# A change to a kernel

A Trainium2 kernel in Tile. Each change is traced through the code before it is run; then its result is given, and at the end why.

## The inputs

From the reference program:

~~~python
D_MODEL = 1024
BATCH = 1
SEQ = 1024
DEPTH = 1
DEC_BATCH = 8
DEC_SEQ = 1
PAST_LEN = 8192
PAGE_SIZE = 128
D_SSM = D_MODEL // 2
GROUP = 16
N_GROUPS = D_SSM // GROUP
P_STATE = 64
D_CONV = D_MODEL // 2
CONV_W = 31
D_FF = -(-8 * D_MODEL // (3 * 256)) * 256
D_IN = D_SSM + 2 * D_CONV + 2 * D_MODEL
DT_MIN = 1e-3
DT_MAX = 1e-1
EPS = 1e-6
kernel_name = "s5_conformer_gated_hybrid_step"
_first_inputs = setup_inputs
_narrow_inputs = setup_inputs
~~~

The reference program's inputs, by name, type and shape:

~~~text
x_prompt: float32 [1, 1024, 1024]
x_sample: float32 [8, 1, 1024]
state_ssm_re: float32 [1, 8, 32, 64]
state_ssm_im: float32 [1, 8, 32, 64]
state_conv: float32 [1, 8, 30, 512]
g_mix: float32 [1, 1024]
w_in: float32 [1, 1024, 3584]
ssm_a_re: float32 [1, 32, 64]
ssm_a_im: float32 [1, 32, 64]
ssm_log_dt: float32 [1, 32]
ssm_b_re: float32 [1, 32, 64, 16]
ssm_b_im: float32 [1, 32, 64, 16]
ssm_c_re: float32 [1, 32, 16, 64]
ssm_c_im: float32 [1, 32, 16, 64]
ssm_d: float32 [1, 512]
w_glu: float32 [1, 512, 2048]
conv_w: float32 [1, 31, 512]
conv_b: float32 [1, 512]
conv_ln_g: float32 [1, 512]
conv_ln_b: float32 [1, 512]
w_pw: float32 [1, 512, 1024]
w_out: float32 [1, 1024, 1024]
g_ffn: float32 [1, 1024]
w_ff_in: float32 [1, 1024, 5632]
w_ff_out: float32 [1, 2816, 1024]
g_final: float32 [1024]
~~~

## The kernel

This version passes the check below. Parts that the changes do not touch are left out, as marked.

~~~python
from contextlib import ExitStack
import concourse.bass as bass
import concourse.tile as tile
from concourse import mybir
from concourse.masks import make_identity
from concourse._compat import with_exitstack
F32 = mybir.dt.float32
F32R = mybir.dt.float32r
I32 = mybir.dt.int32
AF = mybir.ActivationFunctionType
ALU = mybir.AluOpType
MUL, ADD, SUB, MAXI, MINI = ALU.mult, ALU.add, ALU.subtract, ALU.max, ALU.min
P = 128
D = 1024
G = 32
NS = 64
TOK = 1032
MAGIC = 12582912.0
SIN_C = (-0.1666666716337204, 0.00833333283662796, -0.00019841086759697646,
         2.7536436846276047e-06, -2.4079518823327817e-08)
EXP_C = (1.0, 0.5, 0.1666666716337204, 0.04166635125875473, 0.008333282545208931,
         0.0013941391371190548, 0.0001990792661672458)
TWO_PI = (6.28125, 0.0019354820251464844, -1.7484555314695172e-07)
LN2 = (0.693145751953125, 1.428606765330187e-06)
PI = 3.1415927410125732
GELU_A = 1.5957691216057308
GELU_B = 0.07135481627159509
class S5:
    def __init__(self, tc, pool, ps, ins, ident, zi, zd):
        self.tc, self.nc, self.sp, self.ps = tc, tc.nc, pool, ps
        self.ident, self.zi, self.zd = ident, zi, zd
        self.tp = self.bp = None
        (self.sre, self.sim, self.a_re, self.a_im, self.log_dt, self.b_re, self.b_im,
         self.c_re, self.c_im, self.d) = ins
    def t(self, shape, name, tag=None, bufs=1, dt=F32):
        if name[0] == "~":
            return self.tp.tile(shape, dt, name=name[1:], tag=name[1:], bufs=bufs)
        return (self.sp if self.bp is None else self.bp).tile(shape, dt, name=name, tag=tag or name, bufs=bufs)
    def exp(self, out, x, n):
        V = self.nc.vector
# ... lines 41 to 55 left out
    def cmul(self, o_re, o_im, ar, ai, br, bi, shape):
        V = self.nc.vector
# ... lines 58 to 71 left out
    def load_a(self, dma):
        self.an = self.t([G, 2, 2, NS], "~an")
        self.ldt = self.t([P, G], "~ldt")
        dma.dma_start(self.ldt, self.log_dt[0:1, :].to_broadcast([P, G]))
        for i, a in enumerate((self.a_re, self.a_im)):
            dma.dma_start(self.an[:, i], a[0][:, None, :].to_broadcast([G, 2, NS]))
    def load_b(self, dma):
        self.cn = []
        for i, c in enumerate((self.c_re, self.c_im)):
            t = self.t([P, 4, 2, NS], "~cn", bufs=2)
            src = c[0].rearrange("(q g) c p -> (g c) q p", q=4)
            for r in range(2):
                dma.dma_start(t[:, :, r], src)
            self.cn.append(t)
        self.B = []
        for i, b in enumerate((self.b_re, self.b_im)):
            t = self.t([P, G, 16], f"B{i}")
            dma.dma_start(t[0:64], b[0].rearrange("g p c -> p g c"))
            dma.dma_start(t[64:128], t[0:64])
            self.B.append(t)
        self.dn = self.t([16, 512], "dn")
        dma.dma_start(self.dn, self.d[0:1, :].to_broadcast([16, 512]))
# ... lines 94 to 96 left out
    def prep(self):
        nc, V, A, T = self.nc, self.nc.vector, self.nc.scalar, self.nc.tensor
        ident = self.ident
        ps = self.ps.tile([P, 512], F32, name="pa", tag="ms")
# ... lines 101 to 104 left out
        are, aim = aa[:, 0], aa[:, 1]
# ... lines 106 to 147 left out
        pw = self.t([P, 2, 9, G], "pw")
        nc.gpsimd.memset(pw[:, 0, 0], 1.0)
        nc.gpsimd.memset(pw[:, 1, 0], 0.0)
        for k in range(4):
            for r in range(2):
# ... lines 153 to 175 left out
        for i in range(8):
            nc.gpsimd.tensor_copy(pr[:, :, i], pw[:, :, 7 - i])
        qq = self.t([P, 2, 8, G], "~qq")
        qb = [q2[:, r:r + 1].to_broadcast([P, 8, G]) for r in range(2)]
        self.cmul(qq[:, 0], qq[:, 1], pr[:, 0], pr[:, 1], qb[0], qb[1], [8, G])
        self.C1 = self.t([P, 8, G], "C1")
        self.C2 = self.t([P, 8, G], "C2")
        A.copy(self.C1[0:64], qq[0:64, 0])
        A.copy(self.C1[64:128], qq[64:128, 1])
        A.mul(self.C2[0:64], qq[0:64, 1], -1.0)
        A.copy(self.C2[64:128], qq[64:128, 0])
        self.D1 = self.t([P, 8, G], "D1")
        self.D2 = self.t([P, 8, G], "D2")
        A.copy(self.D1[0:64], pw[0:64, 0, 1:9])
        A.mul(self.D1[64:128], pw[64:128, 1, 1:9], -1.0)
        A.mul(self.D2[0:64], pw[0:64, 1, 1:9], -1.0)
        A.mul(self.D2[64:128], pw[64:128, 0, 1:9], -1.0)
        self.ei = self.t([P, 2, G], "ei")
        A.mul(self.ei[0:64, 0], pw[0:64, 1, 1], -1.0)
        A.copy(self.ei[64:128, 0], pw[64:128, 1, 1])
        ec = self.t([P, 2, 16, 16], "ec")
        es = self.t([P, 2, 16, 16], "es")
        self.ec, self.es = ec, es
        nc.gpsimd.memset(ec[:, :, :, 0:1], 1.0)
        nc.gpsimd.memset(es[:, :, :, 0:1], 0.0)
        tt = [self.t([P, 2, 16, 8], f"~dt{i}") for i in range(4)]
        cf = cs[:, :, 128:240].rearrange("p a (k g) -> p a k g", g=16)
        for k in range(4):
            w = 2 ** k
            if k < 3:
                cb, sb_ = (cf[:, r, k:k + 5:4][:, :, :, None].to_broadcast([P, 2, 16, w]) for r in range(2))
                es_ = slice(0, 2)
            else:
                cb, sb_ = (cf[:, r, k:k + 1][:, :, :, None].to_broadcast([P, 1, 16, w]) for r in range(2))
                es_ = slice(0, 1)
            lo, hi = slice(0, w), slice(w, 2 * w)
            ta, tb, tc_, td = (t[:, es_, :, 0:w] for t in tt)
            V.tensor_tensor(ta, ec[:, es_, :, lo], cb, MUL)
# ... lines 214 to 219 left out
        for i in range(2):
            ps = self.ps.tile([P, 512], F32, name="pc", tag="ms")
            for q_ in range(4):
                T.transpose(ps[:, q_ * P:(q_ + 1) * P], self.cn[i][:, q_].rearrange("p a s -> p (a s)"), ident)
            t = self.t([P, G, 16], f"CT{i}")
            A.copy(t.rearrange("p g c -> p (g c)"), ps)
            self.C.append(t)
        self.Cc = self.t([P, G, 16], "Cc")
        A.copy(self.Cc[0:64], self.C[0][0:64])
        A.mul(self.Cc[64:128], self.C[1][64:128], -1.0)
        V.tensor_tensor(self.dn.rearrange("p (g c) -> p g c", g=G),
                        self.dn.rearrange("p (g c) -> p g c", g=G),
                        ident[0:16, None, 0:16].to_broadcast([16, G, 16]), MUL)
        ps = self.ps.tile([P, 512], F32, name="ph", tag="ms")
# ... lines 234 to 237 left out
        self.h0 = self.t([P, 2, 8, G], "h0")
        A.copy(self.h0.rearrange("p r s g -> p (r s g)"), ps)
        self.xs = self.t([P, G, 8], "xs")
        self.hf = self.t([P, G], "hf")
    def coef(self, m):
        nc, V, A, T, SY = self.nc, self.nc.vector, self.nc.scalar, self.nc.tensor, self.nc.sync
        self.E, self.Q, self.cosi = [], [], []
        def build(out, s1, s2, k1, k2, gs):
            tmp = self.t([P, 4, 8, 16], "tmp", bufs=1)
            a = [s[:, gs, None, :].to_broadcast([P, 4, 8, 16]) for s in (s1, s2)]
            c = [k[:, :, gs].rearrange("p i g -> p g i")[:, :, :, None].to_broadcast([P, 4, 8, 16])
                 for k in (k1, k2)]
            V.tensor_tensor(out, a[0], c[0], MUL)
            V.tensor_tensor(tmp, a[1], c[1], MUL)
            V.tensor_tensor(out, out, tmp, ADD)
        pk = self.ps.tile([P, 512], F32, name="pk", tag="ms")
        for h in range(2):
            b = 2 * m + h
            gs = slice(4 * b, 4 * b + 4)
            W = self.t([P, 4, 8, 16], "W", bufs=1)
            build(W, self.B[0], self.B[1], self.C1, self.C2, gs)
            Wf = W.rearrange("p g i c -> p g (i c)")
            pe = self.ps.tile([P, 512], F32, name="pe", tag="ms")
            for g in range(4):
                T.transpose(pe[:, g * P:(g + 1) * P], Wf[:, g], self.ident)
                T.matmul(pk[:, 64 * h + g * 16:64 * h + (g + 1) * 16], Wf[:, g], self.Cc[:, 4 * b + g],
                         start=True, stop=False)
                T.matmul(pk[:, 64 * h + g * 16:64 * h + (g + 1) * 16], self.zd,
                         self.dn[:, (4 * b + g) * 16:(4 * b + g + 1) * 16], start=False, stop=True)
            E = self.t([P, 4, P], "E", bufs=2)
            A.copy(E.rearrange("p g s -> p (g s)"), pe)
            self.E.append(E)
        kv = self.t([P, 8, 16], "kv", bufs=1)
        A.copy(kv.rearrange("p g c -> p (g c)"), pk[:, :128])
        self.M = [self.t([P, 4, 8, 16], "M", bufs=3) for _ in range(2)]
        for h in range(2):
            nc.gpsimd.tensor_copy(self.M[h][:, :, 7], kv[:, 4 * h:4 * h + 4])
        for q in range(2):
            pm = self.ps.tile([P, 512], F32, name="pm", tag="ms")
            ks = range(4 * q, 4 * q + 4) if q == 0 else range(4, 7)
            for i, k in enumerate(ks):
                s = 7 - k
                T.matmul(pm[:, i * P:(i + 1) * P], self.zi[:, 16 * s:16 * s + P],
                         kv.rearrange("p g c -> p (g c)"), start=True, stop=True)
            n = len(ks)
            pv = pm[:, :n * P].rearrange("p (k g c) -> p g k c", k=n, g=8)
            for h in range(2):
                A.copy(self.M[h][:, :, 4 * q:4 * q + n], pv[:, 4 * h:4 * h + 4])
        pc = self.t([P, 3, 4, 8, 16], "pc", bufs=1)
        sl = slice(4 * m, 4 * m + 4)
        e1 = [e[:, 0, sl, None, :].to_broadcast([P, 4, 8, 16]) for e in (self.ec, self.es)]
        e2 = [e[:, 1, sl, 0:8][:, :, :, None].to_broadcast([P, 4, 8, 16]) for e in (self.ec, self.es)]
        V.tensor_tensor(pc[:, 0], e1[0], e2[0], MUL)
        V.tensor_tensor(pc[:, 2], e1[1], e2[1], MUL)
# ... lines 292 to 295 left out
        A.mul(pc[:, 2], pc[:, 1], -1.0)
        pv = pc.rearrange("p s (b i) x y -> p s b (i x y)", i=2)
        for h in range(2):
            b = 2 * m + h
            gs = slice(4 * b, 4 * b + 4)
            t = self.t([P, 2, 4, P], "cosi", bufs=2)
            for hi_ in range(2):
                d = t[:, :, 2 * hi_:2 * hi_ + 2].rearrange("p s i n -> p s (i n)")
                SY.dma_start(d[0:64], pv[64 * hi_:64 * hi_ + 64, 0:2, h])
                SY.dma_start(d[64:128], pv[64 * hi_:64 * hi_ + 64, 0:3:2, h])
            self.cosi.append(t)
            Q = self.t([P, 4, 8, 16], "Q", bufs=2)
            build(Q, self.C[0], self.C[1], self.D1, self.D2, gs)
            self.Q.append(Q)
    def batch(self, b, U, gy_dma):
        nc, V, A, T = self.nc, self.nc.vector, self.nc.scalar, self.nc.tensor
        gs = slice(4 * b, 4 * b + 4)
        h_ = b % 2
        E, Q = self.E[h_], self.Q[h_]
        M = self.M[h_]
        co, si = self.cosi[h_][:, 0], self.cosi[h_][:, 1]
        X = self.t([P, 4, P], "X", tag="XY", bufs=5)
        Y = self.t([P, 4, P], "Y", tag="XY", bufs=5)
        for h in range(2):
            px = self.ps.tile([P, 512], F32, name="px", tag="ms")
            for g in range(2):
                T.matmul(px[:, g * 136:g * 136 + 136], E[:, 2 * h + g], U[:, 2 * h + g, 0:136],
                         start=True, stop=True)
            pv = px[:, :272].rearrange("p (g n) -> p g n", g=2)
            A.copy(X[:, 2 * h:2 * h + 2], pv[:, :, 8:136])
            A.copy(self.xs[:, 4 * b + 2 * h:4 * b + 2 * h + 2], pv[:, :, 0:8])
        def swap(dst, src):
            nc.sync.dma_start(dst[0:64], src[64:128])
            nc.sync.dma_start(dst[64:128], src[0:64])
        swap(Y, X)
        V.tensor_tensor(X, X, co, MUL)
        V.tensor_tensor(Y, Y, si, MUL)
        V.tensor_tensor(X, X, Y, ADD)
        for g in range(4):
            r8 = self.mag[:, 3, 4 * b + g:4 * b + g + 1].to_broadcast([P, P])
            V.tensor_tensor_scan(Y[:, g], r8, X[:, g], 0.0, MUL, ADD)
        swap(X, Y)
        V.tensor_tensor(Y, Y, co, MUL)
        V.tensor_tensor(X, X, si, MUL)
        H = self.t([P, 4, 136], "H", bufs=2)
        nc.gpsimd.memset(H[:, :, 0:1], 0.0)
        V.tensor_tensor(H[:, :, 1:128], Y[:, :, 0:127], X[:, :, 0:127], SUB)
        V.tensor_tensor(self.hf[:, gs], Y[:, :, 127], X[:, :, 127], SUB)
        nc.gpsimd.tensor_copy(H[:, :, 128:136], self.h0[:, 0, :, gs].rearrange("p s g -> p g s"))
        gy = self.t([P, 4, 136], "gy", bufs=2)
        Mf = M.rearrange("p g k c -> p g (k c)")
        Qf = Q.rearrange("p g k c -> p g (k c)")
        for h in range(2):
            py = self.ps.tile([P, 512], F32, name="py", tag="ms")
            for g in range(2):
                o = py[:, g * 136:g * 136 + 136]
                T.matmul(o, Qf[:, 2 * h + g], H[:, 2 * h + g], start=True, stop=False)
                T.matmul(o, Mf[:, 2 * h + g], U[:, 2 * h + g, 8:144], start=False, stop=True)
            o = py[:, :272]
            z = gy[:, 2 * h:2 * h + 2].rearrange("p g n -> p (g n)")
            A.activation(z, o, AF.Square)
            V.scalar_tensor_tensor(z, z, GELU_A / GELU_B, o, ADD, MUL)
            A.activation(z, z, AF.Sigmoid, scale=GELU_B)
            V.tensor_tensor(z, z, o, MUL)
        gy_dma(b, gy)
    def finish(self, rep, imp, res, ims):
        nc, V, A, T = self.nc, self.nc.vector, self.nc.scalar, self.nc.tensor
        ps = self.ps.tile([P, 512], F32, name="pf", tag="ms")
        T.transpose(ps[:G, :P], self.hf, self.ident)
        fo = self.t([G, P], "fo", tag="XY", bufs=5)
        A.copy(fo, ps[:G, :P])
        nc.sync.dma_start(rep[0, 0], fo[:, 0:64])
        nc.sync.dma_start(imp[0, 0], fo[:, 64:128])
        hn = self.t([P, 8, G], "hn", tag="XY", bufs=5)
        h2 = self.t([P, 8, G], "h2", tag="XY", bufs=5)
        V.tensor_tensor(hn, self.h0[:, 0], self.pw[:, 0, 1:2].to_broadcast([P, 8, G]), MUL)
        V.tensor_tensor(h2, self.h0[:, 1], self.ei[:, 0:1].to_broadcast([P, 8, G]), MUL)
        V.tensor_tensor(hn, hn, h2, ADD)
        V.tensor_tensor(hn, hn, self.xs.rearrange("p g s -> p s g"), ADD)
        ps = self.ps.tile([P, 512], F32, name="pf2", tag="ms")
        hv = hn.rearrange("p s g -> p (s g)")
        for q_ in range(2):
            T.transpose(ps[:, q_ * P:(q_ + 1) * P], hv[:, q_ * P:(q_ + 1) * P], self.ident)
        so = self.t([P, 2, P], "so", tag="XY", bufs=5)
        A.copy(so.rearrange("p q n -> p (q n)"), ps[:, :256])
        nc.sync.dma_start(res[0].rearrange("(q s) g p -> (s g) q p", q=2), so[:, :, 0:64])
        nc.sync.dma_start(ims[0].rearrange("(q s) g p -> (s g) q p", q=2), so[:, :, 64:128])
EPS = 1e-6
CH = 344
DFF = 2816
CW = 31
@with_exitstack
def hybrid_step(ctx: ExitStack, tc: tile.TileContext, x_prompt, x_sample, state_ssm_re, state_ssm_im,
                state_conv, g_mix, w_in, ssm_a_re, ssm_a_im, ssm_log_dt, ssm_b_re, ssm_b_im,
                ssm_c_re, ssm_c_im, ssm_d, w_glu, conv_w, conv_b, conv_ln_g, conv_ln_b, w_pw, w_out,
                g_ffn, w_ff_in, w_ff_out, g_final,
                y_p, y_s, re_p, im_p, conv_p, re_s, im_s, conv_s):
    nc = tc.nc
    V, A, T, GP, SY = nc.vector, nc.scalar, nc.tensor, nc.gpsimd, nc.sync
    w_in, w_glu, w_pw, w_out = w_in[0], w_glu[0], w_pw[0], w_out[0]
    w_ff_in, w_ff_out = w_ff_in[0], w_ff_out[0]
    xk = x_prompt[0].rearrange("(j k) d -> k j d", k=8)
    yk = y_p[0].rearrange("(j k) d -> k j d", k=8)
    xsm, ysm = x_sample[:, 0, :], y_s[:, 0, :]
    cp = ctx.enter_context(tc.tile_pool(name="cp", bufs=1))
    wp = ctx.enter_context(tc.tile_pool(name="wp", bufs=2))
    pa = ctx.enter_context(tc.tile_pool(name="pa", bufs=NA))
    mm = ctx.enter_context(tc.tile_pool(name="mm", bufs=2, space=bass.MemoryType.PSUM))
    ms = ctx.enter_context(tc.tile_pool(name="ms", bufs=2, space=bass.MemoryType.PSUM))
    dp = ctx.enter_context(tc.tile_pool(name="dp", bufs=1, space=bass.MemoryType.DRAM))
    ud = dp.tile([512, TOK], F32, name="ud")
    gd = dp.tile([P, G, P], F32, name="gd")
    gds = dp.tile([512, 8], F32, name="gds")
    uid = [0]
    def nm(s):
        uid[0] += 1
        return f"{s}_{uid[0]}"
    def sa(name, shape=(P, TOK), dt=F32):
        return pa.tile(list(shape), dt, name=nm(name), tag="a")
    def sb(name, shape=(P, TOK), dt=F32, tag="b"):
        return pb.tile(list(shape), dt, name=nm(name), tag=tag, bufs=NBT[tag])
    def hp():
        return tc.high_priority(offset=HPO)
    def c3(ap):
        return ap.rearrange("p (c n) -> p c n", c=3)
    def wload(src, r0, kt, c0, pool=None):
        with hp():
            raw = wp.tile([P, kt, P], F32, name=nm("wr"), tag="wr")
            SY.dma_start(raw, src[r0:r0 + kt * P, c0:c0 + P].rearrange("(t p) m -> p t m", p=P))
            hi = wp.tile([P, kt, P], F32R, name=nm("wh"), tag="wh")
            lo = wp.tile([P, kt, P], F32R, name=nm("wl"), tag="wl")
            A.copy(hi, raw)
            V.tensor_tensor(lo, raw, hi.bitcast(F32), SUB)
        return hi, lo
    def mpsum():
        return mm.tile([P, 3, 512], F32, name=nm("mm"), tag="mm")
    def mtile(w, acts, first=True, last=True, pt=None, chunks=(0, 1, 2)):
        hi, lo = w
        n = len(acts)
        for k in range(n):
            ah, al = acts[k]
            for i, (ww, aa) in enumerate(((hi, ah), (hi, al), (lo, ah))):
                for c in chunks:
                    T.matmul(pt[:, c, :CH], ww[:, k], aa[:, c * CH:(c + 1) * CH],
                             start=(k == 0 and i == 0), stop=(k == n - 1 and i == 2))
    def lin(src, c0, acts, r0=0):
        w = wload(src, r0, len(acts), c0)
        pt = mpsum()
        mtile(w, acts, pt=pt)
        return pt[:, :, :CH]
    def split(src, hi, lo, g=None):
        if g is None:
            A.copy(hi, src)
            V.tensor_tensor(lo, src, hi.bitcast(F32), SUB)
        else:
            A.mul(hi, src, g)
            V.scalar_tensor_tensor(lo, src, g, hi.bitcast(F32), MUL, SUB)
    def rsqrt(ss, n, scale, r=P):
        v = cp.tile([P, 9], F32, name=nm("rv"), tag="rv", bufs=2)[:r, :n]
        y = cp.tile([P, 9], I32, name=nm("ry"), tag="ry", bufs=3)[:r, :n]
        t = cp.tile([P, 9], F32, name=nm("rt"), tag="rt", bufs=2)[:r, :n]
# ... lines 457 to 459 left out
        for _ in range(3):
# ... lines 461 to 465 left out
    ident = cp.tile([P, P], F32, name="ident")
    make_identity(nc, ident)
    ones = cp.tile([P, P], F32, name="ones")
    GP.memset(ones, 1.0)
    e5, e5t, est = ExitStack(), ExitStack(), ExitStack()
    sp = e5.enter_context(tc.tile_pool(name="s5p", bufs=1))
    tp = e5t.enter_context(tc.tile_pool(name="s5t", bufs=1))
    px = est.enter_context(tc.tile_pool(name="px", bufs=7))
    groups = ((0, 1, 2), (3, 4, 5), (6, 7, 8))
    xt = [None] * 9
    def load_x(k):
        xt[k] = px.tile([P, D], F32, name=nm("xt"), tag="xt")
        if k < 8:
            SY.dma_start(xt[k], xk[k])
        else:
            SY.dma_start(xt[k][0:8], xsm)
    for k in groups[0]:
        load_x(k)
    gv = cp.tile([28, P], F32, name="gv")
    for r0, src, n in ((0, g_mix, 8), (8, g_ffn, 8), (16, conv_b, 4), (20, conv_ln_g, 4), (24, conv_ln_b, 4)):
        A.dma_start(gv[r0:r0 + n], src[0].rearrange("(r p) -> r p", p=P))
    w01 = [wload(w_in, 0, 8, P * m) for m in range(2)]
    for gr in groups[1:]:
        for k in gr:
            load_x(k)
    pt = ms.tile([P, 512], F32, name="pgv", tag="ms")
    T.transpose(pt[:, :28], gv, ident[:28, :28])
    gt = cp.tile([P, 28], F32, name="gt")
    V.tensor_copy(gt, pt[:, :28])
    gmx, gff, cbt, lng, lnb = (gt[:, a:b] for a, b in ((0, 8), (8, 16), (16, 20), (20, 24), (24, 28)))
    xn = [(sa("xh", dt=F32R), sa("xl", dt=F32R)) for _ in range(8)]
    def norm_group(gr):
        n = len(gr)
        ss = cp.tile([P, 3], F32, name=nm("ss"), tag="ss", bufs=2)
        if 8 in gr:
            GP.memset(ss, 1.0)
        junk = sa("junk", (P, D))
        for i, k in enumerate(gr):
            r = P if k < 8 else 8
# ... lines 505 to 511 left out
        for kt in range(8):
            pt = ms.tile([P, 512], F32, name=nm("ptr"), tag="ms")
            for i, k in enumerate(gr):
                r = P if k < 8 else 8
                T.transpose(pt[:, i * P:i * P + r], xt[k][:r, kt * P:(kt + 1) * P], ident[:r, :r])
            h, l = xn[kt]
            split(pt[:, :w], h[:, c0:c0 + w], l[:, c0:c0 + w], gmx[:, kt:kt + 1])
    def u_out(m, z):
        ut = sa("ut")
        with hp():
            A.copy(c3(ut), z)
        GP.dma_start(ud[m * P:(m + 1) * P], ut)
    up = [mpsum() for _ in range(2)]
    for c, gr in enumerate(groups):
        norm_group(gr)
        for m in range(2):
            mtile(w01[m], xn, pt=up[m], chunks=(c,))
    for m in range(2):
        u_out(m, up[m][:, :, :CH])
    for m in range(2, 4):
        u_out(m, lin(w_in, m * P, xn))
    zi = cp.tile([P, 240], F32, name="zi")
    GP.memset(zi, 0.0)
    GP.tensor_copy(zi[:, :P], ident)
    zd = cp.tile([16, P], F32, name="zd")
    GP.memset(zd, 0.0)
    GP.tensor_copy(zd[:, 112:128], ident[0:16, 0:16])
    est.close()
    s5 = S5(tc, sp, ms, (state_ssm_re, state_ssm_im, ssm_a_re, ssm_a_im, ssm_log_dt, ssm_b_re, ssm_b_im,
                         ssm_c_re, ssm_c_im, ssm_d), ident, zi, zd)
    s5.tp = tp
    s5.load_a(GP)
    s5.load_b(GP)
    s5.prep()
    e5t.close()
    bp = ctx.enter_context(ExitStack())
    s5.bp = bp.enter_context(tc.tile_pool(name="s5b", bufs=1, reuse_waits="tile"))
    def gy_dma(b, gy):
        SY.dma_start(gd[:, 4 * b:4 * b + 4], gy[:, :, 0:128])
        SY.dma_start(gds[64 * b:64 * b + 64].rearrange("(g c) s -> c g s", g=4), gy[0:16, :, 128:136])
    for m in range(4):
        U = s5.bp.tile([P, 8, 144], F32, name=nm("U"), tag="U", bufs=2)
        GP.memset(U[:, :, 0:8], 0.0)
        GP.memset(U[:, :, 136:144], 0.0)
        um = ud[m * P:(m + 1) * P]
        for k in range(8):
            SY.dma_start(U[16 * k:16 * k + 16, :, 8:136],
                         um[:, P * k:P * k + P].rearrange("(g c) j -> c g j", g=8))
        SY.dma_start(U[112:128, :, 0:8], um[:, D:].rearrange("(g c) s -> c g s", g=8))
        SY.dma_start(U[0:16, :, 136:144], um[:, D:].rearrange("(g c) s -> c g s", g=8))
        s5.coef(m)
        for h in range(2):
            s5.batch(2 * m + h, U[:, 4 * h:4 * h + 4], gy_dma)
    s5.finish(re_p, im_p, re_s, im_s)
    bp.close()
    e5.close()
    cc = []
    for m in range(4):
        z = lin(w_in, 1024 + m * P, xn)
        sg = sa("sg")
        with hp():
            A.activation(c3(sg), z, AF.Sigmoid)
        z = lin(w_in, 512 + m * P, xn)
        c = sa("c")
        with hp():
            V.tensor_tensor(c3(c), z, c3(sg), MUL)
        cc.append(c)
    pb = ctx.enter_context(tc.tile_pool(name="pb", bufs=1, reuse_waits="tile"))
    gy = []
    for m in range(4):
        t = sb("gyt")
        for g in range(8):
            SY.dma_start(t[16 * g:16 * g + 16, :D].rearrange("c (k j) -> c k j", k=8),
                         gd[:, 8 * m + g].rearrange("(k c) j -> c k j", k=8))
        SY.dma_start(t[:, D:], gds[m * P:(m + 1) * P])
        h, l = sb("gyh", dt=F32R, tag="gy"), sb("gyl", dt=F32R, tag="gy")
        split(t, h, l)
        gy.append((h, l))
    cwn = cp.tile([CW, 512], F32, name="cwn")
    A.dma_start(cwn, conv_w[0])
    pt = ms.tile([P, 512], F32, name="pcw", tag="ms")
    for m in range(4):
        T.transpose(pt[:, m * CW:(m + 1) * CW], cwn[:, m * P:(m + 1) * P], ident[:CW, :CW])
    cw = cp.tile([P, 4, CW], F32, name="cw")
    A.copy(cw.rearrange("p m i -> p (m i)"), pt[:, :4 * CW])
    scn = sb("scn", (120, 2, 512), tag="mg")
    A.dma_start(scn, state_conv[0].rearrange("(q s) i c -> (s i) q c", q=2))
    A.dma_start(conv_s[0][:, 0:CW - 2], state_conv[0][:, 1:CW - 1])
    ncv = ms.tile([P, 512], F32, name="ncv", tag="ms")
    for m in range(4):
        tq = sb("tq", (P, 40), tag="mg")
        A.copy(tq[:, :32].rearrange("p (j k) -> p k j", j=4),
               cc[m][:, :D].rearrange("p (k j) -> p k j", k=8)[:, :, 124:128])
        A.copy(tq[:, 32:40], cc[m][:, D:])
        T.transpose(ncv[:40, m * P:(m + 1) * P], tq, ident)
    nco = sb("nco", (40, 512), tag="mg")
    A.copy(nco, ncv[:40])
    SY.dma_start(conv_p[0, 0], nco[2:32])
    SY.dma_start(conv_s[0][:, CW - 2], nco[32:40])
    acc = []
    for m in range(4):
        c = cc[m]
        a = sb("acc")
        cv = c[:, :D].rearrange("p (k j) -> p k j", k=8)
        av = a[:, :D].rearrange("p (k j) -> p k j", k=8)
# ... lines 617 to 625 left out
        pt = ms.tile([P, 512], F32, name=nm("psc"), tag="ms")
        for q in range(2):
            T.transpose(pt[:, q * 120:(q + 1) * 120], scn[:, q, m * P:(m + 1) * P], ident[:120, :120])
        pr = cp.tile([P, 8, CW - 1], F32, name=nm("pr"), tag="pr", bufs=1)
        rd = cp.tile([P, 8], F32, name=nm("rd"), tag="rd", bufs=2)
# ... lines 631 to 634 left out
        V.tensor_scalar(a[:, D:], rd, cbt[:, m:m + 1], None, ADD)
        acc.append(a)
    def stat_rstd(ssq, scale, rb):
        pt = ms.tile([P, 512], F32, name=nm("pst"), tag="ms")
        for k in range(9):
            r = P if k < 8 else 8
            T.matmul(pt[:r, k:k + 1], ssq[:, k * P:k * P + r], ones[:, 0:1], start=True, stop=True)
        st = cp.tile([P, 9], F32, name=nm("st"), tag="st", bufs=2)
        GP.memset(st[:, 8:9], 1.0)
        V.tensor_copy(st[:, 0:8], pt[:, 0:8])
        V.tensor_copy(st[0:8, 8:9], pt[0:8, 8:9])
        f = rsqrt(st, 9, scale)
        for q in range(3):
            pt = ms.tile([P, 512], F32, name=nm("prb"), tag="ms")
            ks = range(4 * q, min(4 * q + 4, 9))
            for k in ks:
                r = P if k < 8 else 8
                dg = cp.tile([P, P], F32, name=nm("dg"), tag="dg", bufs=2)
                V.tensor_scalar(dg[:r, :r], ident[:r, :r], f[:r, k:k + 1], None, MUL)
                T.matmul(pt[:, (k - 4 * q) * P:(k - 4 * q) * P + r], ones[:r, :], dg[:r, :r],
                         start=True, stop=True)
            w = 512 if q < 2 else 8
            A.copy(rb[:, 512 * q:512 * q + w], pt[:, :w])
        return rb
    s = sa("lns")
    V.tensor_tensor(s, acc[0], acc[1], ADD)
    V.tensor_tensor(s, s, acc[2], ADD)
    V.tensor_tensor(s, s, acc[3], ADD)
    mu = sa("mu")
    for c in range(3):
        pt = ms.tile([P, 512], F32, name=nm("pmu"), tag="ms")
        T.matmul(pt[:, :CH], ones, s[:, c * CH:(c + 1) * CH], start=True, stop=True)
        A.mul(mu[:, c * CH:(c + 1) * CH], pt[:, :CH], 1.0 / 512)
    sq = sa("lnq")
    for m in range(4):
        V.tensor_tensor(acc[m], acc[m], mu, SUB)
        if m == 0:
            A.activation(sq, acc[m], AF.Square)
        else:
            A.activation(s, acc[m], AF.Square)
            V.tensor_tensor(sq, sq, s, ADD)
    rb = stat_rstd(sq, 1.0 / 512, sa("rb"))
    ch = []
    for m in range(4):
        a = acc[m]
        V.scalar_tensor_tensor(a, a, lng[:, m:m + 1], rb, MUL, MUL)
        sg = sa("csg")
        A.activation(sg, a, AF.Sigmoid, bias=lnb[:, m:m + 1])
        V.scalar_tensor_tensor(a, a, lnb[:, m:m + 1], sg, ADD, MUL)
        h, l = sb("cah", dt=F32R, tag="gy"), sb("cal", dt=F32R, tag="gy")
        split(a, h, l)
        ch.append((h, l))
    mg = []
    for m in range(8):
        z = lin(w_in, 1536 + m * P, xn)
        t = sb("mg", tag="mg")
        with hp():
            A.activation(c3(t), z, AF.Sigmoid)
        z = lin(w_glu, D + m * P, gy)
        sg = sa("ysg")
        with hp():
            A.activation(c3(sg), z, AF.Sigmoid)
            V.tensor_tensor(t, t, sg, MUL)
        z = lin(w_glu, m * P, gy)
        with hp():
            V.tensor_tensor(c3(t), z, c3(t), MUL)
        mg.append(t)
    gb = {}
    def gate_b(m):
        z = lin(w_in, 2560 + m * P, xn)
        gb[m] = sb("gb")
        with hp():
            A.activation(c3(gb[m]), z, AF.Sigmoid)
    mh = []
    def pw(m):
        z = lin(w_pw, m * P, ch)
        with hp():
            V.tensor_tensor(c3(gb[m]), z, c3(gb[m]), MUL)
        V.tensor_tensor(mg[m], mg[m], gb[m], ADD)
        h, l = sa("mh", dt=F32R), sa("ml", dt=F32R)
        split(mg[m], h, l)
        mh.append((h, l))
    for m in range(4):
        gate_b(m)
# ... lines 719 to 723 left out
    x1, xg = [], []
    sq = sb("ssq")
    for m in range(8):
        with hp():
            xc = wp.tile([P, 8, P], F32, name=nm("xc"), tag="wr")
            SY.dma_start(xc, x_prompt[0][:, m * P:(m + 1) * P].rearrange("(j k) d -> j k d", k=8))
        xcs = cp.tile([8, P], F32, name=nm("xcs"), tag="xcs", bufs=2)
        SY.dma_start(xcs, xsm[:, m * P:(m + 1) * P])
        xT = sb("xT")
        for q in range(3):
            pt = ms.tile([P, 512], F32, name=nm("pxt"), tag="ms")
            if q < 2:
                for i in range(4):
                    T.transpose(pt[:, i * P:(i + 1) * P], xc[:, 4 * q + i], ident)
                A.copy(xT[:, 512 * q:512 * q + 512], pt)
            else:
                T.transpose(pt[:, :8], xcs, ident[:8, :8])
                A.copy(xT[:, D:], pt[:, :8])
        z = lin(w_out, m * P, mh)
        x = sb("x1", tag="mg")
        with hp():
            V.tensor_tensor(c3(x), z, c3(xT), ADD)
        x1.append(x)
        if m == 0:
            A.activation(sq, x, AF.Square)
        else:
            A.activation(xT, x, AF.Square)
            V.tensor_tensor(sq, sq, xT, ADD)
        h, l = sb("xgh", dt=F32R, tag="gy"), sa("xgl", dt=F32R)
        split(x, h, l, gff[:, m:m + 1])
        xg.append((h, l))
    rb = stat_rstd(sq, 1.0 / D, sb("rb"))
    def ff_in(n):
        z = lin(w_ff_in, n * P, xg)
        g1, s1 = sb("g1"), sb("s1")
        with hp():
            V.tensor_tensor(c3(g1), z, c3(rb), MUL)
        A.activation(s1, g1, AF.Sigmoid)
        V.tensor_tensor(g1, g1, s1, MUL)
        z = lin(w_ff_in, DFF + n * P, xg)
        with hp():
            V.tensor_tensor(c3(s1), z, c3(rb), MUL)
        V.tensor_tensor(g1, g1, s1, MUL)
        h, l = sa("fh", dt=F32R), sa("fl", dt=F32R)
# ... lines 768 to 772 left out
    for b in range(len(blocks)):
        nxt = []
        last = b == len(blocks) - 1
        if not last:
# ... lines 777 to 779 left out
            for m in range(8):
                z = lin(w_ff_out, m * P, hid, r0=starts[b] * P)
                with hp():
                    V.tensor_tensor(c3(x1[m]), z, c3(x1[m]), ADD)
            nxt += [ff_in(starts[b + 1] + i) for i in range(len(nxt), blocks[b + 1])]
            hid = nxt
    gf = wp.tile([P, D], F32, name="gf", tag="wr")
# ... lines 787 to 789 left out
    for m in range(8):
        raw = wp.tile([P, nb, P], F32, name=nm("wr"), tag="wr")
        SY.dma_start(raw, w_ff_out[starts[-1] * P:, m * P:(m + 1) * P].rearrange("(t p) m -> p t m", p=P))
        if m % 2 == 0:
            hh, ll = sa("wlh", (P, 2, nb, P), F32R), sb("wll", (P, 2, nb, P), F32R)
        h, l = hh[:, m % 2], ll[:, m % 2]
        A.copy(h, raw)
        V.tensor_tensor(l, raw, h.bitcast(F32), SUB)
        wl.append((h, l))
    for gr in groups:
        c0 = gr[0] * P
        w = sum(P if k < 8 else 8 for k in gr)
        for m in range(8):
            pt = ms.tile([P, 512], F32, name=nm("pfo"), tag="ms")
            for k in range(nb):
                for i, (a, b) in enumerate(((0, 0), (0, 1), (1, 0))):
                    T.matmul(pt[:, :w], wl[m][a][:, k], hid[k][b][:, c0:c0 + w],
                             start=(k == 0 and i == 0), stop=(k == nb - 1 and i == 2))
            with hp():
                V.tensor_tensor(x1[m][:, c0:c0 + w], pt[:, :w], x1[m][:, c0:c0 + w], ADD)
        for k in gr:
            r = P if k < 8 else 8
            pt = mpsum()
            for m in range(8):
                T.transpose(pt[:r, m // 4, (m % 4) * P:(m % 4 + 1) * P], x1[m][:, k * P:k * P + r], ident)
            yo = sb("yo", (P, D))
            ss = cp.tile([P, 3], F32, name=nm("ss"), tag="ss", bufs=2)
            A.activation(yo[:r].rearrange("p (a b) -> p a b", a=2), pt[:r, 0:2], AF.Square,
# ... lines 818 to 822 left out
NA = 21
NBT = {"gy": 8, "mg": 8, "b": 6}
HPO = 3000
FBLK = [5, 5, 5, 4, 3]
_INS = ['x_prompt', 'x_sample', 'state_ssm_re', 'state_ssm_im', 'state_conv', 'g_mix', 'w_in', 'ssm_a_re',
        'ssm_a_im', 'ssm_log_dt', 'ssm_b_re', 'ssm_b_im', 'ssm_c_re', 'ssm_c_im', 'ssm_d', 'w_glu', 'conv_w',
        'conv_b', 'conv_ln_g', 'conv_ln_b', 'w_pw', 'w_out', 'g_ffn', 'w_ff_in', 'w_ff_out', 'g_final']
_OUTS = [(1, 1024, 1024), (8, 1, 1024), (1, 1, 32, 64), (1, 1, 32, 64), (1, 1, 30, 512),
         (1, 8, 32, 64), (1, 8, 32, 64), (1, 8, 30, 512)]
def kernel(**inputs):
    import numpy as _np
    import concourse.bacc as _bacc
    from concourse.bass_utils import run_bass_kernel_spmd as _run
    nc = _bacc.Bacc("TRN2", target_bir_lowering=False, num_devices=1)
    arrays, args = {}, []
    for name in _INS:
        a = _np.ascontiguousarray(inputs[name])
        arrays[f"in_{name}_dram"] = a
        args.append(nc.dram_tensor(f"in_{name}_dram", a.shape, mybir.dt.from_np(a.dtype), kind="ExternalInput").ap())
    for i, shape in enumerate(_OUTS):
        args.append(nc.dram_tensor(f"out_{i}_dram", shape, F32, kind="ExternalOutput").ap())
    with tile.TileContext(nc) as tc:
        hybrid_step(tc, *args)
    r = _run(nc, [arrays], core_ids=[0])
    return tuple(r.results[0][f"out_{i}_dram"] for i in range(len(_OUTS)))
~~~

## The check

Each version is built for the chip and then run in the instruction-level simulator with its race detector on. The run must end, and the outputs must be finite and agree with the reference within bounds. A version can fail by a data race, a semaphore race, a deadlock, NaN or inf, wrong values, a read of memory that it has not written, or a refusal by the build. The simulator fills memory that was never written with NaN and refuses most reads of bytes that still belong to an earlier tile. Tile gives a tile its slot at its first write; tiles of one tag take their slots in the order in which the code first writes them, while other ready work may be reordered; a deadlock over slots is found when the kernel is built.

## Change 1, to the kernel above

~~~diff
--- before.py
+++ after.py
@@ -30,6 +30,7 @@
         self.tc, self.nc, self.sp, self.ps = tc, tc.nc, pool, ps
         self.ident, self.zi, self.zd = ident, zi, zd
         self.tp = self.bp = None
+        self.E, self.M, self.Q, self.cosi, self.st = {}, {}, {}, {}, {}
         (self.sre, self.sim, self.a_re, self.a_im, self.log_dt, self.b_re, self.b_im,
          self.c_re, self.c_im, self.d) = ins
     def t(self, shape, name, tag=None, bufs=1, dt=F32):
@@ -190,7 +191,7 @@
         A.mul(self.D1[64:128], pw[64:128, 1, 1:9], -1.0)
         A.mul(self.D2[0:64], pw[0:64, 1, 1:9], -1.0)
         A.mul(self.D2[64:128], pw[64:128, 0, 1:9], -1.0)
-        self.ei = self.t([P, 2, G], "ei")
+        self.ei = self.t([P, 1, G], "ei")
         A.mul(self.ei[0:64, 0], pw[0:64, 1, 1], -1.0)
         A.copy(self.ei[64:128, 0], pw[64:128, 1, 1])
         ec = self.t([P, 2, 16, 16], "ec")
@@ -241,7 +242,6 @@
         self.hf = self.t([P, G], "hf")
     def coef(self, m):
         nc, V, A, T, SY = self.nc, self.nc.vector, self.nc.scalar, self.nc.tensor, self.nc.sync
-        self.E, self.Q, self.cosi = [], [], []
         def build(out, s1, s2, k1, k2, gs):
             tmp = self.t([P, 4, 8, 16], "tmp", bufs=1)
             a = [s[:, gs, None, :].to_broadcast([P, 4, 8, 16]) for s in (s1, s2)]
@@ -266,12 +266,13 @@
                          self.dn[:, (4 * b + g) * 16:(4 * b + g + 1) * 16], start=False, stop=True)
             E = self.t([P, 4, P], "E", bufs=2)
             A.copy(E.rearrange("p g s -> p (g s)"), pe)
-            self.E.append(E)
+            self.E[b] = E
         kv = self.t([P, 8, 16], "kv", bufs=1)
         A.copy(kv.rearrange("p g c -> p (g c)"), pk[:, :128])
-        self.M = [self.t([P, 4, 8, 16], "M", bufs=3) for _ in range(2)]
+        M = [self.t([P, 4, 8, 16], "M", bufs=4) for _ in range(2)]
         for h in range(2):
-            nc.gpsimd.tensor_copy(self.M[h][:, :, 7], kv[:, 4 * h:4 * h + 4])
+            self.M[2 * m + h] = M[h]
+            nc.gpsimd.tensor_copy(M[h][:, :, 7], kv[:, 4 * h:4 * h + 4])
         for q in range(2):
             pm = self.ps.tile([P, 512], F32, name="pm", tag="ms")
             ks = range(4 * q, 4 * q + 4) if q == 0 else range(4, 7)
@@ -282,7 +283,7 @@
             n = len(ks)
             pv = pm[:, :n * P].rearrange("p (k g c) -> p g k c", k=n, g=8)
             for h in range(2):
-                A.copy(self.M[h][:, :, 4 * q:4 * q + n], pv[:, 4 * h:4 * h + 4])
+                A.copy(M[h][:, :, 4 * q:4 * q + n], pv[:, 4 * h:4 * h + 4])
         pc = self.t([P, 3, 4, 8, 16], "pc", bufs=1)
         sl = slice(4 * m, 4 * m + 4)
         e1 = [e[:, 0, sl, None, :].to_broadcast([P, 4, 8, 16]) for e in (self.ec, self.es)]
@@ -303,19 +304,19 @@
                 d = t[:, :, 2 * hi_:2 * hi_ + 2].rearrange("p s i n -> p s (i n)")
                 SY.dma_start(d[0:64], pv[64 * hi_:64 * hi_ + 64, 0:2, h])
                 SY.dma_start(d[64:128], pv[64 * hi_:64 * hi_ + 64, 0:3:2, h])
-            self.cosi.append(t)
+            self.cosi[b] = t
             Q = self.t([P, 4, 8, 16], "Q", bufs=2)
             build(Q, self.C[0], self.C[1], self.D1, self.D2, gs)
-            self.Q.append(Q)
-    def batch(self, b, U, gy_dma):
-        nc, V, A, T = self.nc, self.nc.vector, self.nc.scalar, self.nc.tensor
-        gs = slice(4 * b, 4 * b + 4)
-        h_ = b % 2
-        E, Q = self.E[h_], self.Q[h_]
-        M = self.M[h_]
-        co, si = self.cosi[h_][:, 0], self.cosi[h_][:, 1]
-        X = self.t([P, 4, P], "X", tag="XY", bufs=5)
-        Y = self.t([P, 4, P], "Y", tag="XY", bufs=5)
+            self.Q[b] = Q
+    def swap(self, dst, src):
+        self.nc.sync.dma_start(dst[0:64], src[64:128])
+        self.nc.sync.dma_start(dst[64:128], src[0:64])
+    def s1(self, b, U):
+        A, T = self.nc.scalar, self.nc.tensor
+        E = self.E.pop(b)
+        X = self.t([P, 4, P], "X", tag="XY", bufs=6)
+        Y = self.t([P, 4, P], "Y", tag="XY", bufs=6)
+        self.st[b] = (X, Y, U)
         for h in range(2):
             px = self.ps.tile([P, 512], F32, name="px", tag="ms")
             for g in range(2):
@@ -324,17 +325,25 @@
             pv = px[:, :272].rearrange("p (g n) -> p g n", g=2)
             A.copy(X[:, 2 * h:2 * h + 2], pv[:, :, 8:136])
             A.copy(self.xs[:, 4 * b + 2 * h:4 * b + 2 * h + 2], pv[:, :, 0:8])
-        def swap(dst, src):
-            nc.sync.dma_start(dst[0:64], src[64:128])
-            nc.sync.dma_start(dst[64:128], src[0:64])
-        swap(Y, X)
+        self.swap(Y, X)
+    def s2(self, b):
+        V = self.nc.vector
+        X, Y, _ = self.st[b]
+        co, si = self.cosi[b][:, 0], self.cosi[b][:, 1]
         V.tensor_tensor(X, X, co, MUL)
         V.tensor_tensor(Y, Y, si, MUL)
         V.tensor_tensor(X, X, Y, ADD)
         for g in range(4):
             r8 = self.mag[:, 3, 4 * b + g:4 * b + g + 1].to_broadcast([P, P])
             V.tensor_tensor_scan(Y[:, g], r8, X[:, g], 0.0, MUL, ADD)
-        swap(X, Y)
+        self.swap(X, Y)
+    def s3(self, b, gy_dma):
+        nc, V, A, T = self.nc, self.nc.vector, self.nc.scalar, self.nc.tensor
+        gs = slice(4 * b, 4 * b + 4)
+        X, Y, U = self.st.pop(b)
+        cosi = self.cosi.pop(b)
+        co, si = cosi[:, 0], cosi[:, 1]
+        M, Q = self.M.pop(b), self.Q.pop(b)
         V.tensor_tensor(Y, Y, co, MUL)
         V.tensor_tensor(X, X, si, MUL)
         H = self.t([P, 4, 136], "H", bufs=2)
@@ -362,12 +371,12 @@
         nc, V, A, T = self.nc, self.nc.vector, self.nc.scalar, self.nc.tensor
         ps = self.ps.tile([P, 512], F32, name="pf", tag="ms")
         T.transpose(ps[:G, :P], self.hf, self.ident)
-        fo = self.t([G, P], "fo", tag="XY", bufs=5)
+        fo = self.t([G, P], "fo", tag="XY", bufs=6)
         A.copy(fo, ps[:G, :P])
         nc.sync.dma_start(rep[0, 0], fo[:, 0:64])
         nc.sync.dma_start(imp[0, 0], fo[:, 64:128])
-        hn = self.t([P, 8, G], "hn", tag="XY", bufs=5)
-        h2 = self.t([P, 8, G], "h2", tag="XY", bufs=5)
+        hn = self.t([P, 8, G], "hn", tag="XY", bufs=6)
+        h2 = self.t([P, 8, G], "h2", tag="XY", bufs=6)
         V.tensor_tensor(hn, self.h0[:, 0], self.pw[:, 0, 1:2].to_broadcast([P, 8, G]), MUL)
         V.tensor_tensor(h2, self.h0[:, 1], self.ei[:, 0:1].to_broadcast([P, 8, G]), MUL)
         V.tensor_tensor(hn, hn, h2, ADD)
@@ -376,7 +385,7 @@
         hv = hn.rearrange("p s g -> p (s g)")
         for q_ in range(2):
             T.transpose(ps[:, q_ * P:(q_ + 1) * P], hv[:, q_ * P:(q_ + 1) * P], self.ident)
-        so = self.t([P, 2, P], "so", tag="XY", bufs=5)
+        so = self.t([P, 2, P], "so", tag="XY", bufs=6)
         A.copy(so.rearrange("p q n -> p (q n)"), ps[:, :256])
         nc.sync.dma_start(res[0].rearrange("(q s) g p -> (s g) q p", q=2), so[:, :, 0:64])
         nc.sync.dma_start(ims[0].rearrange("(q s) g p -> (s g) q p", q=2), so[:, :, 64:128])
@@ -549,7 +558,7 @@
     def gy_dma(b, gy):
         SY.dma_start(gd[:, 4 * b:4 * b + 4], gy[:, :, 0:128])
         SY.dma_start(gds[64 * b:64 * b + 64].rearrange("(g c) s -> c g s", g=4), gy[0:16, :, 128:136])
-    for m in range(4):
+    def load_u(m):
         U = s5.bp.tile([P, 8, 144], F32, name=nm("U"), tag="U", bufs=2)
         GP.memset(U[:, :, 0:8], 0.0)
         GP.memset(U[:, :, 136:144], 0.0)
@@ -559,9 +568,20 @@
                          um[:, P * k:P * k + P].rearrange("(g c) j -> c g j", g=8))
         SY.dma_start(U[112:128, :, 0:8], um[:, D:].rearrange("(g c) s -> c g s", g=8))
         SY.dma_start(U[0:16, :, 136:144], um[:, D:].rearrange("(g c) s -> c g s", g=8))
-        s5.coef(m)
-        for h in range(2):
-            s5.batch(2 * m + h, U[:, 4 * h:4 * h + 4], gy_dma)
+        return U
+    s5.coef(0)
+    U = None
+    for t in range(10):
+        if t < 8:
+            if t % 2 == 0:
+                U = load_u(t // 2)
+            s5.s1(t, U[:, 4 * (t % 2):4 * (t % 2) + 4])
+        if 1 <= t < 9:
+            s5.s2(t - 1)
+        if t >= 2:
+            s5.s3(t - 2, gy_dma)
+        if t % 2 == 1 and t < 7:
+            s5.coef(t // 2 + 1)
     s5.finish(re_p, im_p, re_s, im_s)
     bp.close()
     e5.close()
@@ -587,6 +607,21 @@
         h, l = sb("gyh", dt=F32R, tag="gy"), sb("gyl", dt=F32R, tag="gy")
         split(t, h, l)
         gy.append((h, l))
+    mg = []
+    for m in range(8):
+        z = lin(w_in, 1536 + m * P, xn)
+        t = sb("mg", tag="mg")
+        with hp():
+            A.activation(c3(t), z, AF.Sigmoid)
+        z = lin(w_glu, D + m * P, gy)
+        sg = sa("ysg")
+        with hp():
+            A.activation(c3(sg), z, AF.Sigmoid)
+            V.tensor_tensor(t, t, sg, MUL)
+        z = lin(w_glu, m * P, gy)
+        with hp():
+            V.tensor_tensor(c3(t), z, c3(t), MUL)
+        mg.append(t)
     cwn = cp.tile([CW, 512], F32, name="cwn")
     A.dma_start(cwn, conv_w[0])
     pt = ms.tile([P, 512], F32, name="pcw", tag="ms")
@@ -684,21 +719,6 @@
         h, l = sb("cah", dt=F32R, tag="gy"), sb("cal", dt=F32R, tag="gy")
         split(a, h, l)
         ch.append((h, l))
-    mg = []
-    for m in range(8):
-        z = lin(w_in, 1536 + m * P, xn)
-        t = sb("mg", tag="mg")
-        with hp():
-            A.activation(c3(t), z, AF.Sigmoid)
-        z = lin(w_glu, D + m * P, gy)
-        sg = sa("ysg")
-        with hp():
-            A.activation(c3(sg), z, AF.Sigmoid)
-            V.tensor_tensor(t, t, sg, MUL)
-        z = lin(w_glu, m * P, gy)
-        with hp():
-            V.tensor_tensor(c3(t), z, c3(t), MUL)
-        mg.append(t)
     gb = {}
     def gate_b(m):
         z = lin(w_in, 2560 + m * P, xn)
~~~

### Trace

**Step 1. The hunks.**
- `__init__`: `self.E, self.M, self.Q, self.cosi, self.st` become dicts.
- `ei`: shape `[P, 2, G]` to `[P, 1, G]`, 256 to 128 bytes.
- `coef`: list resets removed; E, cosi and Q are keyed by b; tag M goes from 3 to 4 slots, keyed `2*m+h`.
- `batch` is cut into `s1` (px, X, xs, swap), `s2` (rotation, scans, swap) and `s3` (rotation back, H, py, gy, output). XY goes from 5 to 6 slots.
- `finish`: XY `bufs=6`.
- U loading becomes `load_u`; a ten-trip software pipeline replaces the loop over m.
- The `mg` loop (8 tiles, pool `pb`, tag "mg") moves from after `ch` to before `cwn`, `scn`, `tq`, `nco`. `NBT` is unchanged.

**Step 2. Names and `ei`.**
Writes go to `self.ei[0:64, 0]` and `[64:128, 0]`. The printed read is `self.ei[:, 0:1]`, which still fits. Index 1 is never touched in printed lines.
`E.pop(b)` runs in s1(b). `cosi[b]` is read in s2(b) and popped in s3(b), as are M and Q. coef(0) fills keys 0 and 1 before t=0; coef(1) runs at the end of t=1 and fills 2 and 3; coef(3) runs at t=5 and fills 6 and 7, used from t=6. Every key exists before its use.

**Step 3. Do the pipeline's tags close a slot cycle?**
- E, 2 slots: coef(1) follows s1(0) and s1(1), its readers. Fine.
- M, 4 slots: coef(1) takes slots 3 and 4. coef(2) at the end of t=3 follows s3(0) and s3(1). Fine.
- XY, 6 slots: t=0,1,2 take all six. s1(3) at t=3 needs X0 and Y0, last read in s3(0) at t=2. Fine.
- U, 2 slots: load_u(2) at t=4 needs U0, last read in s3(1) at t=3. Fine.
- Q and cosi, 2 slots: coef(1) at t=1 writes Q[2] and cosi[2], while Q[0] and cosi[0] are last read in s3(0) at t=2, later in the code. Does s3(0) depend on Q[2]? Its inputs are X0, Y0, cosi[0], M[0], Q[0], U0 and h0, and it needs slots for H, gy and py. The "ms" tiles written before py are pk, pe, pm of coef(1) and px of s1(2). They need W, tmp, kv, M[2], M[3], E[2], E[3], U1 and XY slots, none of which wait on Q[2] or cosi[2]. tmp for Q[2] is not wanted by s3. Since other ready work may be reordered, s3(0) can go first. Q[3] and cosi[3] wait in the same way on s3(1) at t=3, preceded by s1(3) and s2(2). s2(2) needs cosi[2], which s3(0) freed. No cycle.
- Last trips: t=8 runs s2(7) and s3(6), t=9 runs s3(7). `finish` then reads hf and xs, all written.

**Step 4. Space in the S5 phase.**
Growth is one M slot and one XY slot, 4096 bytes, less 128.
- pa: 21 × 4128 = 86688. wp: 6 × 4096 = 24576.
- cp, printed tags: rsqrt's tags 448, ident 512, ones 512, gv 512, gt 128, ss 64, zi 960, zd 512, cwn 2048, cw 512, pr 960, rd 64, st 128, dg 1024, xcs 1024: 9408.
- s5p, printed tags: B 4096, dn 2048, pw 2304, C1/C2/D1/D2 4096, ei 128, ec/es 4096, CT 4096, Cc 2048, h0 2048, xs 1024, hf 128, mag at least 512: 26624.
- s5b: tmp 2048, W 2048, E 4096, kv 512, M 8192, pc 6144, cosi 8192, Q 4096, XY 12288, H 4352, gy 4352, U 9216: 65536.

The sum is 212832. The Trainium skill's SBUF page gives about 208 KiB usable, so next to nothing remains. Parts of prep, rsqrt and norm_group are left out and could hold another small tile, so the total is not fully formed. The printed lines fit.

**Step 5. Tags of the moved `mg` loop.**
"a", 21 slots: xn holds 16 and cc holds 4, leaving one for `ysg`. Each `ysg` is released after `V.tensor_tensor(t, t, sg, MUL)`, so one slot serves all eight.
"gy", 8 slots: the gy splits fill all eight; their last reads are in the moved loop, before `cah`/`cal` take them. Fine.
"b", 6 slots: gyt is released by each split. Fine.
PSUM "mm": each z is evacuated within its trip. Fine.

**Step 6. Tag "mg" itself: who frees a slot for `scn`?**
`NBT = {"gy": 8, "mg": 8, "b": 6}`. The moved loop runs m=0..7 and writes eight tiles by `A.activation(c3(t), z, AF.Sigmoid)`, taking slots 0 to 7. None is freed there: the tiles go to `mg.append(t)`, and their next readers are in pw: `V.tensor_tensor(mg[m], mg[m], gb[m], ADD)` and `split(mg[m], h, l)`.
Next in code order comes `scn = sb("scn", (120, 2, 512), tag="mg")`, first written by the `state_conv` DMA. It is the ninth tile of eight slots, so it waits for one of mg[0..7] to be released, which requires some pw(m).

**Step 7. Can pw(0) run without `scn`?**
pw(m) does `z = lin(w_pw, m * P, ch)`. ch comes from `split(a, h, l)` with a = acc[m], after the subtraction of mu and the multiplication by rb. mu is read from `pmu` PSUM tiles of tag "ms", in 2 slots.
Before `pmu`, that tag's order holds the four `psc` tiles, first written by `T.transpose(pt[...], scn[:, q, m * P:(m + 1) * P], ident[:120, :120])`. Tiles of one tag are first written in code order, so `pmu` cannot precede `psc`, and `psc` needs `scn`. This does not rest on the hidden lines that fill `rd`, which feeds `a[:, D:]`.
`ncv`, also "ms", is written only from `tq`, itself tag "mg" and behind `scn`; it blocks the same way.

**Step 8. Could reordering escape it?**
Hoisting `scn` ahead of mg[7] would break the first-write order of the tag. Issuing pw(0) early needs ch. `reuse_waits="tile"` changes no capacity: eight live tiles in eight slots leave none. Earlier, scn, four tq and nco took six slots and were read out before the eight mg tiles came, so the waits resolved. The move reverses this: scn waits for mg[0], mg[0] for pw(0), pw(0) for ch, ch for mu, mu for psc, psc for scn. The cycle is closed on every schedule.

**Step 9. Weighing.**
The S5 pipeline holds on the printed lines. Space is tight but sums to within the limit; a refusal there is possible only through unseen tiles. The certain fault is the "mg" tag: eight live gate tiles with `scn` behind them. The build should find this slot deadlock before anything is simulated.

Verdict before the run: it deadlocks (chance of passing: 3 in 100).

### Result

The version deadlocked.

~~~text
DeadlockException: Deadlock detected!
Tile xcs_427_5534 (needed by I-5535, InstDMACopy from kernel.py::751) is waiting for a slot of tag 'xcs' of pool 'cp' (bufs=2); all of that tag's slots are held by xcs_401_5321, xcs_414_5427.
Tile scn_253_3859 (needed by I-3860, InstDMACopy from kernel.py::633) is waiting for a slot of tag 'mg' of pool 'pb' (bufs=8); all of that tag's slots are held by mg_145_2561, mg_159_2732, mg_173_2903, mg_187_3074, mg_201_3245, mg_215_3416, mg_229_3587, mg_243_3758.
Tile gb_325_4519 (needed by I-4520, InstActivation from kernel.py::727) is waiting for a slot of tag 'b' of pool 'pb' (bufs=6); all of that tag's slots are held by acc_259_3883, acc_263_3951, acc_267_4019, acc_271_4087, gb_315_4357, gb_320_4438.
Tile mm_334_4608 (needed by I-4609, InstMatmult from kernel.py::448) is waiting for a slot of tag 'mm' of pool 'mm' (bufs=2); all of that tag's slots are held by mm_324_4446, mm_329_4527.
Tile wh_343_4734 (needed by I-4736, InstTensorCopy from kernel.py::436) is waiting for a slot of tag 'wh' of pool 'wp' (bufs=2); all of that tag's slots are held by wh_332_4604, wh_337_4685.
Tile wr_353_4862 (needed by I-4863, InstDMACopy from kernel.py::433) is waiting for a slot of tag 'wr' of pool 'wp' (bufs=2); all of that tag's slots are held by wr_342_4732, wr_347_4813.
If the tiles on a line above must be live at the same time, raise bufs= for their tag or give some of them another tag.
  line 864, in kernel: with tile.TileContext(nc) as tc:
~~~

## Trying a fix

Steps 6 to 8 found it: scn_253_3859, needed by I-3860, waits while mg_145_2561 to mg_243_3758 hold all 8 slots of tag 'mg'. The staging tiles scn, tq and nco need slots outside that tag; tag 'b' has them once gyt is split.

~~~diff
--- before.py
+++ after.py
@@ -630,15 +630,15 @@
     cw = cp.tile([P, 4, CW], F32, name="cw")
     A.copy(cw.rearrange("p m i -> p (m i)"), pt[:, :4 * CW])
-    scn = sb("scn", (120, 2, 512), tag="mg")
+    scn = sb("scn", (120, 2, 512))
     A.dma_start(scn, state_conv[0].rearrange("(q s) i c -> (s i) q c", q=2))
     A.dma_start(conv_s[0][:, 0:CW - 2], state_conv[0][:, 1:CW - 1])
     ncv = ms.tile([P, 512], F32, name="ncv", tag="ms")
     for m in range(4):
-        tq = sb("tq", (P, 40), tag="mg")
+        tq = sb("tq", (P, 40))
         A.copy(tq[:, :32].rearrange("p (j k) -> p k j", j=4),
                cc[m][:, :D].rearrange("p (k j) -> p k j", k=8)[:, :, 124:128])
         A.copy(tq[:, 32:40], cc[m][:, D:])
         T.transpose(ncv[:40, m * P:(m + 1) * P], tq, ident)
-    nco = sb("nco", (40, 512), tag="mg")
+    nco = sb("nco", (40, 512))
     A.copy(nco, ncv[:40])
     SY.dma_start(conv_p[0, 0], nco[2:32])
~~~

Tag 'b' has 6 slots of 4128 bytes: scn takes 4096, and scn, four tq and nco fill six. Afterwards scn and four acc need five; scn goes after the last psc, before any acc must be freed for the third gb. No slot is added, so space is unchanged. The four acc names are 4 apart, which fits acc, psc, pr and rd alone. What remains is any fault this one hid. Chance of passing: 87 in 100.

The patched version passed the check.

The run confirms that eight gate tiles fit once the six staging tiles (`scn`, four `tq` and `nco`) leave tag "mg", and that the deadlock hid no second fault that the check reports; it tested the hunks only together and not on a chip. The patch cures the fault for the check. It gives up some freedom: `scn`, `tq` and `nco` now share six slots with `gyt`, `acc` and `gb`. That the left-out convolution lines make no tile named through `nm` was inferred from the message's numbering.

## Why change 1 failed

The deciding rule, from the message and the stated rules of Tile, is that a tile waits for a slot of its tag and that tiles of one tag are first written in code order. In the passing kernel the `mg` loop stood after `ch`, so `scn`, the four `tq` and `nco` came before the gate tiles in the order of the tag, and neither their slots nor their readers waited for a gate tile to be released.

On a chip. The build stops while the instructions are being ordered, so no program exists and nothing reaches a chip.

The trace in hindsight. Steps 6 to 8 decided it, and they hold. Step 4 left next to nothing by its sum and rested in part on left-out lines of prep, rsqrt and norm_group, and said so. The patched version passes with the ten-trip pipeline and the early `mg` loop kept, so neither the S5 slots of step 3 nor the space of step 4 was at fault. The trace named no second fault, and the run showed none.

To carry over. When a loop that leaves its tiles live is moved ahead of other tiles of the same tag, count the live ones against `bufs`, then check whether the readers that free them depend on a later tile of that tag.
